# A change to a kernel

A Trainium2 kernel in raw Bass. Each change is traced through the code before it is run; then its result is given, and at the end why.

## The inputs

From the reference program:

~~~python
D_MODEL = 1024
BATCH = 1
SEQ = 256
DEPTH = 2
GRID_W = 64
N_BRANCH = 4
BRANCH_W = 256
HEAD_DIM = 64
ATT_HEADS = 4
ATT_KV_HEADS = 2
ATT_BLOCK = 128
ROPE_THETA = 10000.0
QK_EPS = 1e-6
RW_HEADS = 4
RW_DECAY_LORA = 64
RW_A_LORA = 64
RW_G_LORA = 128
RW_GN_EPS = 64e-5
RW_SIZES = (BRANCH_W, BRANCH_W, BRANCH_W, RW_DECAY_LORA, RW_DECAY_LORA, RW_A_LORA, RW_G_LORA)
RW_COLS = sum(RW_SIZES)
S5_GROUP = 16
S5_GROUPS = BRANCH_W // S5_GROUP
S5_STATE = 64
ML_HEADS = 4
ML_CHUNK = 64
ML_CONV_W = 5
IN_SIZES = (ATT_HEADS * HEAD_DIM, ATT_KV_HEADS * HEAD_DIM, ATT_KV_HEADS * HEAD_DIM, RW_COLS, BRANCH_W,
            2 * BRANCH_W, BRANCH_W, 2 * ML_HEADS, 2 * ML_HEADS, BRANCH_W)
IN_COLS = sum(IN_SIZES)
D_FF = 2816
N_EXPERTS = 8
TOP_K = 2
D_FF_EXPERT = 3584
N_DENSE = (DEPTH + 1) // 2
N_MOE = DEPTH // 2
ALPHA = (2 * DEPTH) ** 0.25
BETA = (8 * DEPTH) ** -0.25
LN_EPS = 1e-5
kernel_name = 'hybrid_gated_parallel_encoder'
~~~

The reference program's inputs, by name, type and shape:

~~~text
x: float32 [1, 256, 1024]
w_in: float32 [2, 1024, 2896]
b_in: float32 [2, 2896]
att_gq: float32 [2, 64]
att_gk: float32 [2, 64]
rw_mix: float32 [2, 2, 1088]
rw_w0: float32 [2, 2, 256]
rw_w2: float32 [2, 2, 64, 256]
rw_a0: float32 [2, 256]
rw_a2: float32 [2, 64, 256]
rw_g2: float32 [2, 128, 256]
rw_kk: float32 [2, 256]
rw_ka: float32 [2, 256]
rw_rk: float32 [2, 4, 64]
rw_ln_g: float32 [2, 256]
rw_ln_b: float32 [2, 256]
s5_lam_re: float32 [2, 2, 16, 64]
s5_lam_im: float32 [2, 2, 16, 64]
s5_log_dt: float32 [2, 2, 16]
s5_b_re: float32 [2, 16, 64, 16]
s5_b_im: float32 [2, 16, 64, 16]
s5_c_re: float32 [2, 2, 16, 16, 64]
s5_c_im: float32 [2, 2, 16, 16, 64]
s5_d: float32 [2, 256]
s5_glu_w: float32 [2, 256, 256]
s5_glu_b: float32 [2, 256]
ml_conv_w: float32 [2, 5, 512]
ml_conv_b: float32 [2, 512]
ml_ib: float32 [2, 2, 4]
ml_fb: float32 [2, 2, 4]
w_gate: float32 [2, 4, 1024, 1024]
b_gate: float32 [2, 4, 1024]
w_branch: float32 [2, 4, 256, 1024]
w_out: float32 [2, 1024, 1024]
ln1_g: float32 [2, 1024]
ln1_b: float32 [2, 1024]
ffn_w1: float32 [1, 1024, 2816]
ffn_w3: float32 [1, 1024, 2816]
ffn_w2: float32 [1, 2816, 1024]
moe_router: float32 [1, 1024, 8]
moe_w1: float32 [1, 8, 1024, 3584]
moe_w3: float32 [1, 8, 1024, 3584]
moe_w2: float32 [1, 8, 3584, 1024]
ln2_g: float32 [2, 1024]
ln2_b: float32 [2, 1024]
~~~

## The kernel

This version passes the check below. Parts that the changes do not touch are left out, as marked.

~~~python
from contextlib import ExitStack
import numpy as np
import concourse.bass as bass
from concourse import mybir
from concourse.alu_op_type import AluOpType as ALU
F32 = mybir.dt.float32
I32 = mybir.dt.int32
U32 = mybir.dt.uint32
ACT = mybir.ActivationFunctionType
AX = mybir.AxisListType.X
P = 128
T = 256
TT = T // P
D = 1024
KT = D // P
# ... lines 16 to 21 left out
DFF = 2816
# ... lines 23 to 33 left out
UNIT = 3 * KT * P
# ... lines 35 to 39 left out
FF_STEPS = DFF // P
FF_PAIRS = FF_STEPS // 2
# ... lines 42 to 50 left out
PV = {}
for _name, _n in [("b_in", NTILE), ("gqk", 3), ("mix", 18), ("w0", 4), ("a0", 2), ("kk", 2), ("ka", 2), ("rk", 2),
                  ("lng", 2), ("lnb", 2), ("lre", 16), ("lim", 16), ("ldt", 16), ("s5d", 2), ("glub", 2),
                  ("convw", 20), ("convb", 4), ("ifb", 1), ("bgate", 32)]:
    PV[_name] = (sum(n for _, n in PV.values()), _n)
NPV = sum(n for _, n in PV.values())
PM = {}
for _name, _n in [("a2", W), ("g2", W), ("w2", W), ("bre", 2 * P), ("bim", 2 * P), ("cre", 512), ("cim", 512),
                  ("glu", 2 * W), ("router", KT * NE)]:
    PM[_name] = (sum(n for _, n in PM.values()), _n)
NPM = sum(n for _, n in PM.values())
CO = {}
for _name, _n in [("trow", T), ("eps", 8), ("ones", P), ("ident", P), ("mean64", P), ("sum64", P), ("rot", P), ("cos", T), ("sin", T), ("cmask", 4 * CH),
# ... lines 64 to 66 left out
    CO[_name] = (sum(n for _, n in CO.values()), _n)
NCO = sum(n for _, n in CO.values())
EARLY = CO["ident"][0]
def constants():
    c = np.zeros((P, NCO), np.float32)
    def put(name, a):
        at, n = CO[name]
# ... lines 74 to 96 left out
    for d in range(2):
        for lev in range(6):
            s = 1 << lev
            pair = j // (2 * s) == i // (2 * s)
            lo, hi = (j, i) if d == 0 else (i, j)
            lm.append(pair & (lo // s % 2 == 0) & (hi // s % 2 == 1))
# ... lines 103 to 120 left out
def bc(ap, axis, n):
    a = ap.unsqueeze(axis)
    shape = list(a.shape)
    shape[axis] = n
    return a.to_broadcast(shape)
def encoder(nc, A):
    with ExitStack() as ctx:
# ... lines 128 to 131 left out
        banks = [ctx.enter_context(nc.psum_tensor(f"bank{i}", [P, 512], F32)) for i in range(8)]
# ... lines 133 to 135 left out
        xT = sb("xT", [P, KT, T])
# ... lines 137 to 144 left out
        ln_cols = sb("ln_cols", [P, 2 * DEPTH, 2, KT])
# ... lines 146 to 151 left out
        def area(at, *shape):
            n = int(np.prod(shape))
            assert at + n <= ARENA, (at, shape)
            v = arena[:, at:at + n]
            if len(shape) == 1:
                return v
            names = "abcde"[:len(shape)]
            return v.rearrange(f"p ({' '.join(names)}) -> p {' '.join(names)}", **dict(zip(names, shape)))
# ... lines 160 to 162 left out
        def V(name, k=0, n=1):
            at, _ = PV[name]
# ... lines 165 to 170 left out
        S = {n: sem(n) for n in (
            "bank_filled", "act_freed", "dve_freed", "act_step", "dve_step", "x_lo_loaded", "x_hi_loaded", "w0_loaded", "early_loaded", "cst_loaded", "pv_loaded", "pm_loaded", "pv2_loaded", "pm2_loaded",
            "lnp_loaded", "ln_cols_loaded", "xT_ready", "xT_ready_dve", "p_ready", "pads_zeroed", "unit_used", "stored",
            "at_qg", "at_sq", "at_rs", "at_qr", "at_v", "at_max", "at_exp", "at_p", "at_pT", "at_done",
            "rw_params", "rw_scaled", "rw_shift", "rw_th", "rw_tg", "rw_sg", "rw_ta", "rw_tw", "rw_gate", "rw_kk",
            "rw_sq", "rw_ss", "rw_bonus", "rw_V", "rw_cum", "rw_exp", "rw_feat", "rw_tok", "rw_M", "rw_CT", "rw_P",
            "rw_X", "rw_XT", "rw_Z", "rw_U", "rw_Y", "rw_S", "rw_yc", "rw_ysq", "rw_rs", "rw_done",
            "s5_par", "s5_mag", "s5_c", "s5_bu", "s5_rn", "s5_fr", "s5_cos", "s5_sin", "s5_prod", "s5_read", "s5_poly", "s5_th", "s5_g",
# ... lines 179 to 185 stand in the diff
            "wT_ready", "passes_ready", "ids_ready", "rank_moved",
            "ys_ready", "yT_turned", "ys_lo", "ys_hi",
            "z_filled", "z_init", "z_added", "selw_turned", "y_part", "xs_staged", "xg_gathered",
            "xg_moved", "part_filled")}
        slot_loaded = [sem(f"slot{i}_loaded") for i in range(RING)]
        extra_loaded = [sem(f"extra{i}_loaded") for i in range(EX_RING - RING)]
        issued = {}
        def inc(ins, name):
            issued[name] = issued.get(name, 0) + 1
            return ins.then_inc(S[name], 1)
        def stepper(eng, own):
            def step(ins, name=None, hold=True):
                name = name or own
                inc(ins, name)
                if hold:
                    eng.wait_ge(S[name], issued[name])
# ... lines 202 to 215 left out
        for L in range(DEPTH):
# ... lines 217 to 227 left out
            if L == 0:
                for s in range(FF_STEPS):
                    add_unit(("ff", s), A["ffn_up"][s].unsqueeze(1), (1, 2 * D))
# ... lines 231 to 285 left out
        merged = x_tok.rearrange("p a d -> p (a d)").rearrange("p (k t) -> p k t", k=KT)
# ... lines 287 to 297 left out
        def gates_done(L, br, k):
            return 16 * L + GATES.index((br, k)) + 1
        def sums_done(L, br, k):
            return 16 * L + 4 * BRANCHES.index(br) + k + 1
        extra = [area(UNIT * k, UNIT) for k in range(EX_RING - RING)]
        ln_gb = area(9216, 2, D)
# ... lines 304 to 312 stand in the diff
        ys_part, x_cols = area(14372, 2 * P), area(14628, TT, 2 * P)
        ys = area(12836, D)
        sel, selw, selwT = area(15396, TT, CAP), area(18640, TT, P), area(15780, T)
        ro = area(16036, 40, 16)
        logitsT = area(16800, T)
        CAPP = 96
        yT = area(17100, 2, KT, CAPP)
        z_sum = xT.rearrange("p k t -> p (k t)").rearrange("p (a d) -> p a d", a=TT)
# ... lines 321 to 324 left out
        def wait_xT(eng, call, tt, kt):
            if kt % 4 == 0 and not tt:
                eng.wait_ge(S["xT_ready"], 4 * (call - 1) + kt // 4 + 1)
            elif kt % 2 == 0 and tt:
                name, value = ("xT_ready", 4 * (call - 1) + 3) if kt < 4 else ("xT_ready_dve", 2 * (call - 1) + 1)
                eng.wait_ge(S[name], value + kt % 4 // 2)
        FILL_GATES = {0: (0, 3), 1: (1, 0), 2: (1, 1), 3: (1, 2), 4: (1, 3)}
        ROWS_LEVEL, TOKENS_LEVEL = 3, (1, 2)
# ... lines 333 to 339 stand in the diff
        FINAL_BANK = (4, 5, 7, 3)
        FIRST_GATHERS = ((0, (0, 1, 2, 3)), (1, (4, 5)), (7, (6, 7)))
        BLOCKS = EX_STEPS // EX_RING
        HIDDEN_BANK, HIDDEN_LAST = (0, 1, 0, 1, 0, 1, 4), (3, 3, 2, 2, 2, 2, 7)
        ACTIVE_H = ff_h.rearrange("p a b -> p (a b)")[:, 0:EX_RING * CAP].rearrange("p (a b) -> p a b", a=EX_RING)
# ... lines 345 to 354 left out
        def _(pe):
            releases = {}
            def open_bank(name, release, count=None, bank=None):
                n = len(jobs)
                releases[release] = count or releases.get(release, 0) + 1
                if bank is None:
# ... lines 361 to 363 left out
                job_at[name] = n % RB if bank is None else bank
# ... lines 365 to 369 left out
            def fill(ins, name=None):
                inc(ins, "bank_filled")
# ... lines 372 to 376 left out
            def transposed_x(call, ready, beside):
                for tt in range(TT):
                    for hf in range(2):
                        ready(tt, hf)
                        if tt and hf:
                            b = open_bank(("xT", call, tt, hf), "xT_ready_dve", 2 * call)
                        else:
                            b = open_bank(("xT", call, tt, hf), "xT_ready", 4 * (call - 1) + (4 if tt else hf + 1))
# ... lines 385 to 387 left out
                        fill(last, ("xT", call, tt, hf))
                    if tt == 0:
                        beside(0, range(0, 4))
                beside(0, range(4, KT))
                beside(1, range(KT))
            def project_first(tt, kts):
                w = unit_wait(pe, ("in", 1, 0))
                if tt == 0 and kts[0] == 0:
                    open_bank(("in", 1, 0), "p_ready", bank=6)
                for kt in kts:
                    wait_xT(pe, 2, tt, kt)
                    for j in range(2):
                        last = mm(banks[6][:, j * T + tt * P:j * T + (tt + 1) * P], w[:, j, kt * P:(kt + 1) * P],
                                  xT[:, kt, tt * P:(tt + 1) * P], start=(tt == kt == j == 0), stop=(kt == KT - 1),
# ... lines 402 to 405 left out
            def hidden_first(tt, kts):
                u0 = first_ff[0]
                for i in range(2):
                    if tt == 0 and kts[0] == 0:
                        pe.wait_ge(slot_loaded[i], 16 * slot_uses(u0 + i))
                    for g in range(2):
                        for kt in kts:
                            if i == g == 0:
                                wait_xT(pe, 1, tt, kt)
                            last = mm(banks[6 + i][:, g * T + tt * P:g * T + (tt + 1) * P],
                                      ring[:, i, (g * KT + kt) * P:(g * KT + kt + 1) * P],
                                      xT[:, kt, tt * P:(tt + 1) * P], start=(tt == kt == g == 0), stop=(kt == KT - 1),
                                      skip_group_check=True)
                    if tt:
                        inc(last, "h_filled")
                        unit_ends(("ff", i), "h_filled")
            def route_first(tt, kts):
                if tt == 0 and kts[0] == 0:
                    open_bank(("logits",), "dve_freed", bank=6)
                for kt in kts:
                    wait_xT(pe, 3, tt, kt)
                    for c in range(0, P, STRIP):
                        o = tt * P + c
                        last = mm(banks[6][c:c + STRIP, tt * NE:(tt + 1) * NE], xT[:, kt, o:o + STRIP],
                                  M("router", kt * NE, NE), start=(tt == kt == 0), stop=(kt == KT - 1),
# ... lines 431 to 433 left out
            def residual(bank, tt, hf, kind, first=True):
                for q in range(4):
                    for c in range(0, P, STRIP):
                        o = tt * P + c
                        last = mm(bank[c:c + STRIP, q * P:(q + 1) * P], xT[:, 4 * hf + q, o:o + STRIP], resid(kind),
                                  start=(first and q == 0), stop=False, skip_group_check=True)
                return last
            def project(L):
                j = 2 * L
                for k, (j0, n) in list(enumerate(IN_UNITS))[L:]:
# ... lines 444 to 448 left out
                    for i in range(n):
# ... lines 450 to 453 left out
                        for kt in range(KT):
                            if j == 0 and kt % 4 == 0:
                                pe.wait_ge(S[("x_lo_loaded", "x_hi_loaded")[kt // 4]], 16)
                            last = mm(b[:, (j % 2) * T:(j % 2 + 1) * T], w[:, i, kt * P:(kt + 1) * P], xT[:, kt, :],
                                      start=(kt == 0), stop=(kt == KT - 1))
# ... lines 459 to 461 left out
                        if i == n - 1:
                            if not bank_full:
                                inc(last, "unit_used")
# ... lines 465 to 682 left out
            def s5_read(L, n):
                d, half = n // 2, n % 2
# ... lines 685 to 687 left out
                for k in range(4):
                    for i in range(4):
                        col = (0, 1, 2, 2)[k]
                        last = mm(banks[6 + half][32 * i:32 * i + 32, 0:T],
                                  s5_cc[:, col, (d * S5T + half * 4 + i) * 32:(d * S5T + half * 4 + i + 1) * 32],
                                  s5_pr[k][:, i, :], start=(d == 0 and k == 0), stop=(d == 1 and k == 3),
                                  skip_group_check=True)
                inc(last, "s5_read")
# ... lines 696 to 762 left out
            def gate(L, br, k, halves=(0, 1), bank=None):
                name = ("gate", L, br, k)
                if 0 in halves:
                    unit_wait(pe, name)
                    open_bank(name, "mg_gate", bank=bank)
                w, b = stream[units[name]][2], banks[job_at[name]]
                for q in halves:
                    for kt in range(KT):
                        last = mm(two(b)[:, q, :], w[:, q, kt * P:(kt + 1) * P], xT[:, kt, :],
                                  start=(kt == 0), stop=(kt == KT - 1))
# ... lines 773 to 775 left out
            def branch(L, br, quarters, halves=(0, 1), bank=None):
# ... lines 777 to 779 left out
                for k in quarters:
                    if 0 in halves:
                        open_bank(("br", L, br, k), "mg_sum", bank=bank)
# ... lines 783 to 791 left out
            def out_residual(L):
                align(2 * 4)
                for k in range(4):
                    residual(open_bank(("out", L, k), "ln_z"), k // 2, k % 2, True)
            def out_projection(L):
                b = [banks[job_at["out", L, k]] for k in range(4)]
                for u in range(4):
# ... lines 799 to 803 left out
                    for c, k in order:
                        kt = 2 * u + c
                        last = mm(b[k][:, :], merged[:, kt, (k // 2) * P:(k // 2 + 1) * P],
                                  w[:, c, (k % 2) * 512:(k % 2 + 1) * 512], start=False, stop=(kt == KT - 1),
                                  skip_group_check=True)
                        if kt == KT - 1:
                            fill(last)
                    if u < 3:
                        inc(last, "unit_used")
                    unit_ends(("out", L, u), "unit_used" if u < 3 else "bank_filled")
            def all_banks_free():
                for n in range(max(0, len(jobs) - RB), len(jobs)):
# ... lines 816 to 841 stand in the diff
                h = lambda odd, tt: h_all[:, 2 * p + odd, tt * P:(tt + 1) * P]
                half = lambda odd, hf: w[:, odd, hf * 512:(hf + 1) * 512]
                sums, w_sums = h_sum[:, p % 2], up_sum[p % 2]
                sides = {"P1": (h(0, 0), half(0, 0)), "P2": (h(1, 0), half(1, 0)), "P3": (sums[:, 3], half(1, 1)),
                         "P4": (h(1, 1), w_sums[:, 3]), "P5": (sums[:, 0], w_sums[:, 0]),
# ... lines 847 to 858 stand in the diff
                    if end:
                        inc(last, "dn_part")
                if not end:
                    inc(last, "unit_used")
                unit_ends(("down", p), "dn_part" if end else "unit_used")
# ... lines 864 to 869 stand in the diff
                        pe.wait_ge(S["h_ready"], 2)
# ... lines 871 to 879 stand in the diff
                assert len(jobs) % RB == 0
                all_banks_free()
                z_start(range(0, 2))
                pe.wait_ge(S["ro_done"], 1)
                b = open_bank(("rank",), "dve_freed", bank=7)
# ... lines 885 to 890 left out
            def z_start(parts):
                for k in parts:
                    residual(banks[2 + k], k // 2, k % 2, False).then_inc(S["z_filled"], 1)
            def experts():
                h0 = FF_STEPS
                used_before["experts"] = issued["unit_used"]
                pe.wait_ge(S["sel_ready"], 1)
                for bank, kts in FIRST_GATHERS:
                    for k, kt in enumerate(kts):
                        last = gather(banks[bank], k * CAP, lambda tt, c: x_tok[:, tt, kt * P + c:kt * P + c + STRIP])
# ... lines 901 to 904 left out
                def turn_y(bank, at, src, dts):
                    for n, dt in enumerate(dts):
                        last = nc.tensor.transpose(bank[0:CAP, at + n * P:at + (n + 1) * P], src[:, dt, 0:CAP], ident)
                    return last
                def turn(bank, at, src):
                    for c in range(0, P, STRIP):
                        last = mm(bank[c:c + STRIP, at:at + P], src[:, c:c + STRIP], ident, start=True, stop=True)
                    return last
                def block(it, at, n):
                    loads = pe.snap(at * 16)
                    steps = pe.snap(at * EX_RING)
                    def hidden(s):
                        sem_, before = ex_loaded[s]
                        pe.wait_ge(sem_, loads + 16 * (before + 1))
                        pe.wait_ge(S["h_ready"], steps + (h0 + s - HIDDEN_LAST[s] + 1))
                        strips(ex_slot[s], xg, banks[HIDDEN_BANK[s]], n)
                    def down(s):
                        pe.wait_ge(S["h_ready"], steps + (h0 + s + 1))
                        for dt in range(KT):
# ... lines 924 to 960 left out
                with pe.Fori(0, passes) as ps:
                    for first, end in CLASSES:
                        with pe.Fori(first, end) as e:
                            it = pe.snap(ps * NE + e)
                            turn_selw(it + 1)
                            with pe.Fori(0, BLOCKS) as b:
                                block(it, pe.snap(it * BLOCKS + b), PLACES[first])
# ... lines 968 to 986 left out
            def gather(bank, at, cols):
                for tt in range(TT):
                    for c in range(0, P, STRIP):
                        last = mm(bank[c:c + STRIP, at:at + CAP], cols(tt, c), sel[:, tt, :], start=(tt == 0),
                                  stop=(tt == 1), skip_group_check=True)
                return last
            def strips(w, rhs, bank, n):
                for g in range(2):
                    for kt in range(KT):
                        for c in range(0, P, STRIP):
                            at = (g * KT + kt) * P + c
                            last = mm(bank[c:c + STRIP, g * CAP:g * CAP + n], w[:, at:at + STRIP], rhs[:, kt, 0:n],
                                      start=(kt == 0), stop=(kt == KT - 1), skip_group_check=True)
                last.then_inc(S["h_filled"], 1)
            for L in range(DEPTH):
# ... lines 1002 to 1009 left out
                for k in range(4):
                    if k >= 2:
                        pe.wait_ge(S["mg_sum"], sums_done(L, 3, k - 2))
                    branch(L, 3, (k,), bank=6 + k % 2)
# ... lines 1014 to 1028 left out
        def flat(a):
            return a.rearrange("p a b -> p (a b)")
        @block.scalar
        def _(act):
            step = stepper(act, "act_step")
            f = nc.scalar.activation
            def read_xT(call, parts):
                for tt, hf, ks in parts:
                    b = bank_of(act, ("xT", call, tt, hf))
                    for k in ks:
                        kt = 4 * hf + k
                        ins = f(xT[:, kt, tt * P:(tt + 1) * P], b[:, k * P:(k + 1) * P], ACT.Identity,
                                scale=ln_cols[:, call - 1, 0, kt:kt + 1], bias=ln_cols[:, call - 1, 1, kt:kt + 1])
                        if k == 3 or (tt and k == 1):
                            step(ins, "xT_ready", hold=False)
# ... lines 1044 to 1091 left out
            def s5_tables(L, part):
                q = lambda k: s5_q[:, k, :]
                if part == 0:
                    act.wait_ge(S["s5_par"], 3 * L + 1)
                    step(f(q(1), V("ldt", 0, 16), ACT.Exp), "s5_mag")
                if part == 1:
# ... lines 1098 to 1124 left out
            def rwkv(L):
# ... lines 1126 to 1141 left out
                for q in range(2):
                    b = bank_of(act, ("rwV", L, q))
                    step(nc.scalar.copy(rw_Vt[:, q, :, :].rearrange("p a b -> p (a b)"), b[:, 0:T]), "rw_V")
# ... lines 1145 to 1147 left out
                step(nc.scalar.copy(flat(rw_gate), b[:, :]), "rw_gate")
# ... lines 1149 to 1158 left out
                for lev in range(6):
                    if lev in TOKENS_LEVEL:
                        k = TOKENS_LEVEL.index(lev)
                        for dp in range(4):
                            b = bank_of(act, ("rwt", L, k, dp))
                            for odd in (0, 64):
                                for h in (0, 64):
                                    to = 64 - h if k else h
                                    ins = nc.scalar.copy((rw_Bt, rw_Kt)[k][to:to + 64, dp, odd // 64::2, :],
                                                         b[odd:odd + 64, 0:T].rearrange("p (c t) -> p c t", c=2)[:, :, h:h + 64])
                            step(ins, "rw_tok", hold=False)
                    for d in range(2):
# ... lines 1171 to 1174 left out
                        if lev == 5 and d == 0:
                            b = bank_of(act, ("rwZ", L, 0))
                            step(nc.scalar.copy(flat(rw_Z), b[:, 0:T]), "rw_Z", hold=False)
                        b = bank_of(act, ("rwP", L, lev, d))
                        step(nc.scalar.copy(flat(rw_P[:, 8 * d:8 * d + 8, :]), b[:, :]), "rw_P")
                    beside(L, lev)
                for s in range(NCH):
                    if s:
                        b = bank_of(act, ("rwZ", L, s))
                        step(nc.scalar.copy(flat(rw_Z), b[:, 0:T]), "rw_Z")
                    b = bank_of(act, ("rwU", L, s))
                    step(nc.scalar.copy(flat(rw_U), b[:, 0:T]), "rw_U")
# ... lines 1187 to 1202 left out
            def s5_end(L):
# ... lines 1204 to 1211 left out
                step(nc.scalar.copy(flat(at_v), b[:, 0:T]), "at_v")
# ... lines 1213 to 1219 left out
            def mlstm(L):
# ... lines 1221 to 1223 left out
                for tt in range(TT):
                    ins = nc.scalar.copy(ml_vt[:, tt, :, 0:HD],
# ... lines 1226 to 1259 left out
            def gate_hidden(s, i, n, bank, first=False, before=0):
                act.wait_ge(S["h_filled"], before + (s + 1))
                if not first:
                    act.wait_ge(S["h_ready"], before + (s - 1))
                f(ff_sl[:, i % 2, 0:n], bank[:, 0:n], ACT.Silu).then_inc(S["h_silu"], 1)
            def dense():
# ... lines 1266 to 1277 stand in the diff
                act.wait_ge(S["dn_part"], 1)
                step(nc.scalar.copy(dn_mix[3], banks[DOWN_BANK["P1"]][:, :]), "dn_copied", hold=False)
            def experts():
                act.wait_ge(S["xg_filled"], 3)
                bank, kts = FIRST_GATHERS[2]
                for k, kt in enumerate(kts):
                    f(xg[:, kt, :], banks[bank][:, k * CAP:(k + 1) * CAP], ACT.Identity, scale=ln_cols[:, 2, 0, kt:kt + 1],
                      bias=ln_cols[:, 2, 1, kt:kt + 1]).then_inc(S["xg_ready"], 1)
                act.wait_ge(S["z_filled"], 4)
                for k in range(4):
                    nc.scalar.copy(z_sum[:, k // 2, (k % 2) * 512:(k % 2 + 1) * 512], banks[2 + k][:, :])\
# ... lines 1289 to 1291 left out
                h0 = FF_STEPS
                with act.Fori(0, passes) as ps:
                    for e in range(NE):
# ... lines 1295 to 1297 left out
                        for s in range(EX_STEPS):
                            b = s // EX_RING
                            if s % EX_RING == 0:
                                if b or e:
                                    act.wait_ge(S["xg_gathered"], at + b)
                                nc.scalar.copy(x_cols, x_tok[:, :, 2 * P * b:2 * P * (b + 1)])\
                                    .then_inc(S["xs_staged"], 1)
                            gate_hidden(h0 + s, s, PLACES[e], banks[HIDDEN_BANK[s % EX_RING]], before=steps)
                    act.wait_ge(S["xg_gathered"], ps * (NE * BLOCKS) + NE * BLOCKS)
                act.wait_ge(S["yT_turned"], 1)
                nc.scalar.copy(ys[0:CAP, 0:512], banks[0][0:CAP, :]).then_inc(S["ys_lo"], 1)
# ... lines 1309 to 1334 left out
        def _(dve):
# ... lines 1336 to 1344 left out
            def rotate(L):
                for n, (a, m) in enumerate(((0, 2), (2, 1))):
                    b = bank_of(dve, ("rot", L, n))
                    step(tt_(at_t[:, a:a + m, :], b[:, 0:m * T].rearrange("p (a b) -> p a b", a=m),
                             bc(C("sin"), 1, m), ALU.mult), "dve_freed")
                step(tt_(at_qr, at_qg, bc(C("cos"), 1, 3), ALU.mult))
# ... lines 1351 to 1353 left out
            def attention(L):
# ... lines 1355 to 1359 left out
                for n in range(4):
# ... lines 1361 to 1363 left out
                    step(tt_(at_p[:, n, :, :], at_p[:, n, :, :], bc(sm, 2, T), ALU.mult), "at_p")
# ... lines 1365 to 1378 left out
            def s5_tables(L, part):
                q = lambda k: s5_q[:, k, :]
                if part == 0:
                    step(ts(q(0), V("lre", 0, 16), -1e-4, None, ALU.min), "s5_par")
                if part == 1:
# ... lines 1384 to 1388 left out
                    step(tt_(q(8), q(4), q(8), ALU.subtract))
                    step(ts(q(7), q(8), 2.0, None, ALU.mult))
                    step(ts(q(6), q(7), MAGIC, -MAGIC, ALU.add, ALU.add))
                    step(tt_(q(7), q(7), q(6), ALU.subtract))
# ... lines 1393 to 1400 left out
                if part == 2:
                    dve.wait_ge(S["s5_mag"], 4 * L + 4)
                    step(ts(q(14), q(2), -1.0, None, ALU.is_ge))
                    step(ts(q(15), q(5), 1.0, None, ALU.subtract))
                    step(tt_(q(13), q(13), q(15), ALU.subtract))
# ... lines 1406 to 1424 left out
                    step(tt_(q(21), q(21), q(22), ALU.subtract))
                    step(tt_(q(21), q(21), q(18), ALU.mult))
            def beside(L, lev):
# ... lines 1428 to 1443 left out
                if lev == ROWS_LEVEL:
                    dve.wait_ge(S["ml_ln"], L + 1)
                    step(stt(r[2], r[1], 0.0, r[2], ALU.min, ALU.subtract))
# ... lines 1447 to 1614 left out
            def s5_fraction(L, n):
                dve.wait_ge(S["s5_rn"], 4 * L + n + 1)
                step(tt_(flat(s5_fr), flat(s5_rn), flat(s5_fr), ALU.subtract), "s5_fr", hold=False)
            def s5(L):
                q = lambda k: s5_q[:, k, :]
                s5_fraction(L, 0)
                for n in range(4):
                    cos, sin = s5_cos[n % 2], s5_sin[n % 2]
                    d, half = n // 2, n % 2
                    lane = d * S5T + half * 4
# ... lines 1625 to 1627 left out
                    br, bi = (s5_bu[:, 4 * half:4 * half + 4, k, :] for k in range(2))
# ... lines 1629 to 1642 left out
                    step(tt_(s5_t2, s5_t2, s5_t1, ALU.subtract))
# ... lines 1644 to 1669 left out
            def mlstm(L):
# ... lines 1671 to 1684 left out
                def weights(h):
                    dve.wait_ge(S["ml_E"], 4 * L + h + 1)
                    dve.wait_ge(S["ml_S"], 4 * L + h + 1)
                    pair = lambda a: a.rearrange("p a b c -> p a (b c)")
                    step(tt_(pair(ml_W), pair(ml_E), bc(flat(ml_S[:, h % 2, :, :]), 1, 2), ALU.mult), "ml_W")
# ... lines 1690 to 1717 left out
            def read_xT(call):
                b = bank_of(dve, ("xT", call, 1, 1))
                for k in range(4):
                    kt = 4 + k
                    ins = ts(xT[:, kt, P:2 * P], b[:, k * P:(k + 1) * P], ln_cols[:, call - 1, 0, kt:kt + 1],
                             ln_cols[:, call - 1, 1, kt:kt + 1], ALU.mult, ALU.add)
                    if k % 2:
                        step(ins, "xT_ready_dve", hold=False)
# ... lines 1726 to 1736 left out
            def down_mix(k):
                P_ = lambda name: banks[DOWN_BANK[name]][:, :]
                u2, u3, u4, p1 = dn_mix
                c = lambda n: dn_sum[:, n, :]
                if k == 0:
                    dve.wait_ge(S["dn_copied"], 1)
                    dve.wait_ge(S["dn_part"], 2)
                    step(tt_(c(0), p1, P_("P2"), ALU.add), hold=False)
                    dve.wait_ge(S["dn_part"], 3)
                    step(tt_(u2, p1, P_("P6"), ALU.add))
                if k == 1:
                    dve.wait_ge(S["dn_part"], 4)
                    step(tt_(u4, u2, P_("P5"), ALU.add))
                    dve.wait_ge(S["dn_part"], 5)
                    step(tt_(c(1), u4, P_("P3"), ALU.add))
                if k == 2:
                    dve.wait_ge(S["dn_part"], 6)
                    step(tt_(u3, u2, P_("P7"), ALU.add))
                    dve.wait_ge(S["dn_part"], 7)
                    step(tt_(c(2), u3, P_("P4"), ALU.add), hold=False)
# ... lines 1757 to 1760 left out
            def norm(k, sums, scale, name=None):
                for tt in range(TT):
                    for hf in range(2):
                        if k == 1 and tt == 0:
                            down_mix(hf)
                        step(nc.vector.bn_stats(ln_bs[:, tt, hf, :], sums(tt, hf)), hold=hf == 1)
# ... lines 1767 to 1769 left out
                    if k == 3:
                        dve.wait_ge(S["lnp_loaded"], 16)
                        for hf in range(2):
                            o = slice(hf * 512, (hf + 1) * 512)
                            step(stt(x_tok[:, tt, o], sums(tt, hf), ln_mv[:, tt, 0:1], ln_gb[:, 0, o], ALU.subtract,
# ... lines 1775 to 1777 left out
                    for hf in range(2):
                        o = slice(hf * 512, (hf + 1) * 512)
                        if k == 3:
                            step(stt(x_tok[:, tt, o], x_tok[:, tt, o], ln_rstd[:, tt:tt + 1], ln_gb[:, 1, o], ALU.mult,
                                     ALU.add), "ln_done", hold=False)
# ... lines 1783 to 1810 stand in the diff
                t = lambda k: up_sum[p % 2][:, k]
                a11, a21, a12, a22 = (h_all[:, 2 * p + odd, tt * P:(tt + 1) * P] for odd in range(2) for tt in range(2))
                s_ = lambda k: h_sum[:, p % 2, k]
                step(tt_(t(2), b22, b12, ALU.subtract), hold=False)
                step(tt_(s_(2), a11, a21, ALU.subtract), hold=False)
                step(tt_(s_(0), a21, a22, ALU.add), hold=False)
                step(tt_(t(0), b12, b11, ALU.subtract))
                step(tt_(s_(1), s_(0), a11, ALU.subtract), hold=False)
# ... lines 1819 to 1851 stand in the diff
                        dve.wait_ge(*down_done(p))
                        down_sums(p + 2)
                    if p == S5_TABLES_AT[0]:
                        dve.wait_ge(S["pv2_loaded"], 16)
                        params(1)
                    if p in S5_TABLES_AT:
# ... lines 1858 to 1864 left out
            def router():
# ... lines 1866 to 1875 left out
                e8 = bc(C("e8"), 1, 2)
                tt_(w2_(R(6)), e8, bc(ix[:, :, 0], 2, NE), ALU.is_equal)
                step(tt_(w2_(R(7)), e8, bc(ix[:, :, 1], 2, NE), ALU.is_equal))
                step(tt_(R(0), R(6), R(7), ALU.add), "ro_done")
                step(tt_(R(4)[:, 0:2], m[:, :, 1], m[:, :, 0], ALU.subtract), "ro_diff")
# ... lines 1881 to 1894 left out
            def route_weights():
                R = lambda k: ro[:, k, :]
                w2_ = lambda a: a.rearrange("p (t e) -> p t e", t=2)
                tt_(w2_(R(8)), w2_(R(6)), bc(R(5)[:, 0:2], 2, NE), ALU.mult)
                step(tt_(w2_(R(9)), w2_(R(7)), bc(R(5)[:, 2:4], 2, NE), ALU.mult))
# ... lines 1900 to 1904 left out
            def order_experts():
                step(stt(key, counts, float(NE), C("tie"), ALU.mult, ALU.add))
                step(tt_(scratch, bc(key, 1, NE), bc(key, 2, NE), ALU.is_gt))
                step(nc.vector.tensor_reduce(place, scratch, AX, ALU.add))
                step(tt_(at_place, bc(C("turn"), 2, NE), bc(place, 1, NE), ALU.is_equal))
                step(tt_(scratch, at_place, bc(counts, 1, NE), ALU.mult))
                step(nc.vector.tensor_reduce(in_place, scratch, AX, ALU.add))
            def count_passes():
                over = flat(ro[:, 20:22, :])[:, 0:3 * NE]
                step(tt_(over.rearrange("p (k e) -> p k e", k=3), bc(in_place, 1, 3),
# ... lines 1915 to 1918 left out
            def order_columns():
                w2_ = lambda a: a.rearrange("p (t e) -> p t e", t=2)
                big = flat(ro[:, 20:28, :]).rearrange("p (t a e) -> p t a e", t=2, a=NE)
                step(tt_(scratch, at_place, bc(C("e8"), 1, NE), ALU.mult))
                step(nc.vector.tensor_reduce(ro[:, 32, 0:NE], scratch, AX, ALU.add))
                step(cp(ex_id[:, :], ro[:, 32, 0:NE]), "ids_ready", hold=False)
                for dst, src in ((rank9, ro[:, 10, :]), (choice9, ro[:, 0, :]), (weight9, ro[:, 8, :])):
                    step(tt_(big, bc(at_place, 1, 2), bc(w2_(src), 2, NE), ALU.mult))
                    step(nc.vector.tensor_reduce(dst[:, :, 0:NE], big, AX, ALU.add))
                later = flat(ro[:, 20:23, :]).rearrange("p (t e k) -> p t e k", t=2, e=NE)
                step(tt_(later, bc(rank9[:, :, 0:NE], 3, 3),
                         bc(C("places").rearrange("p (k e) -> p e k", k=3), 1, 2), ALU.is_ge))
                step(nc.vector.tensor_reduce(w2_(ro[:, 33, :]), later, AX, ALU.add))
                step(tt_(w2_(ro[:, 33, :]), w2_(ro[:, 33, :]), bc(C("skip"), 1, 2), ALU.mult))
# ... lines 1933 to 1935 left out
                step(ts(rank9[:, :, NE:NE + 1], rank9[:, :, 0:1], PASS, None, ALU.subtract))
            def experts():
                h0 = FF_STEPS
# ... lines 1939 to 1949 left out
                def expert(it, e):
# ... lines 1951 to 1953 left out
                    for s in range(EX_STEPS):
                        b, i = s // EX_RING, s % EX_RING
                        bank = banks[HIDDEN_BANK[i]]
                        dve.wait_ge(S["h_silu"], steps + (h0 + s + 1))
# ... lines 1958 to 1963 left out
                        tt_(ACTIVE_H[:, i, 0:PLACES[e]], ff_sl[:, s % 2, 0:PLACES[e]],
                            bank[:, CAP:CAP + PLACES[e]], ALU.mult)\
                            .then_inc(S["h_ready"], 1)
# ... lines 1967 to 1980 left out
                        if b == BLOCKS - 1:
                            dve.wait_ge(S["xg_ready"], KT * it + 2 * KT)
# ... lines 1983 to 1999 left out
                for n, (bank, kts) in enumerate(FIRST_GATHERS[0:2]):
                    dve.wait_ge(S["xg_filled"], n + 1)
                    for k, kt in enumerate(kts):
                        normed(xg, kt, banks[bank][:, k * CAP:(k + 1) * CAP]).then_inc(S["xg_ready"], 1)
                dve.wait_ge(S["xg_ready"], KT)
# ... lines 2005 to 2011 left out
                with dve.Fori(0, passes) as ps:
                    for e in range(NE):
                        expert(dve.snap(ps * NE + e), e)
                    ts(rank9, rank9, PASS, None, ALU.subtract).then_inc(S["rank_moved"], 1)
# ... lines 2016 to 2021 left out
            for part in range(3):
# ... lines 2023 to 2046 left out
        def _(sp):
            def load(u, end=None):
                _, src, dst = stream[u]
# ... lines 2050 to 2053 left out
            first = stream[0][2]
            sp.dma_start(xT[:, 0:4, :], A["xT"][:, 0:4, :]).then_inc(S["x_lo_loaded"], 16)
            sp.dma_start(first[:, 0, :], A["w_in"][0, 0]).then_inc(S["w0_loaded"], 16)
            sp.dma_start(xT[:, 4:KT, :], A["xT"][:, 4:KT, :]).then_inc(S["x_hi_loaded"], 16)
            sp.dma_start(first[:, 1, :], A["w_in"][0, 1]).then_inc(slot_loaded[0], 16)
# ... lines 2059 to 2097 left out
        def _(pool):
# ... lines 2099 to 2131 left out
    flat = cols.reshape(-1)
# ... lines 2133 to 2227 left out
~~~

## The check

Each version is built for the chip and then run in the instruction-level simulator with its race detector on. The run must end, and the outputs must be finite and agree with the reference within bounds. A version can fail by a data race, a semaphore race, a deadlock, NaN or inf, wrong values, a read of memory that it has not written, or a refusal by the build. The simulator fills memory that was never written with NaN and refuses most reads of bytes that still belong to an earlier tile.

## Change 1, to the kernel above

~~~diff
--- before.py
+++ after.py
@@ -179,7 +179,7 @@
             "s5_glu", "s5_done",
             "ml_conv", "ml_tanh", "ml_qk", "ml_f", "ml_ln", "ml_rows", "ml_col", "ml_v", "ml_S", "ml_D", "ml_E",
             "ml_W", "ml_em", "ml_h", "ml_done", "ml_o", "ml_stored", "ml_G",
-            "x_sums", "up_first", "up_copied", "dn_copied", "up_sums", "up_freed", "gate_summed", "dn_sums", "dn_part",
+            "dn_copied", "dn_sums", "dn_part",
             "mg_gate", "mg_sum", "mg_done", "ln_sum", "ln_sd", "ln_z", "ln_z2", "ln_done", "h_filled", "h_silu",
             "h_ready", "y_lo", "y_hi",
             "ro_done", "ro_diff", "ro_exp", "sel_ready", "xg_filled", "xg_ready", "sc_filled",
@@ -304,9 +304,8 @@
         ln_bs, ln_mv, ln_rstd = area(11264, TT, 2, 6), area(11288, TT, 2), area(11292, TT)
         ff_sl, ff_h = area(11300, 2, T), area(11812, 4, T)
         up_sum = [area(9216, 4, 512), area(12836, 4, 512)]
-        x_sum, h_all = area(7168, 4, 4, P), area(1536, FF_STEPS, T)
+        h_all = area(1536, FF_STEPS, T)
         h_sum = area(0, 2, 4, P)
-        up_mix = area(14884, 8, P)
         dn_sum = area(7168, 4, 512)
         dn_mix = [area(12836 + 512 * k, 512) for k in range(4)]
         xg, xg_next = area(12836, KT, CAP), area(13604, KT, CAP)
@@ -333,7 +332,7 @@
         S5_BU_AT, S5_READ_AT, S5_ANGLE_AT = 1, {6: 0, 8: 1, 10: 2}, {1: 0, 3: 1, 5: 2, 7: 3}
         S5_TABLES_AT, S5_WEIGHTS_AT = (0, 2, 4), 6
         BRANCH_DONE = [("at_done", 4), ("rw_done", 1), ("s5_done", 1), ("ml_done", 1)]
-        UP_BANKS = ((0, 1, 4), (2, 3, 5))
+        UP_BANKS = (0, 1, 2, 3)
         DOWN_BANK = {"P1": 0, "P2": 4, "P3": 6, "P4": 5, "P5": 7, "P6": 1, "P7": 2}
         DOWN_FIRST = ("P1", "P2", "P4", "P5", "P6", "P3", "P7")
         DOWN_LAST = ("P1", "P2", "P6", "P5", "P3", "P7", "P4")
@@ -816,26 +815,13 @@
                     pe.wait_ge(S[jobs[n][0]], jobs[n][1])
             def hidden(n):
                 w = unit_wait(pe, ("ff", n))[:, 0, :]
-                a, b, first = (banks[k] for k in UP_BANKS[n % 2])
-                if n >= 4:
-                    pe.wait_ge(S["up_freed"], n - 3)
-                def product(out, left, right):
-                    for k in range(4):
-                        last = mm(out, left[:, k * P:(k + 1) * P], right[:, k, :], start=(k == 0), stop=(k == 3))
-                    return last
-                quarter = lambda g, half: w[:, (2 * g + half) * 512:(2 * g + half + 1) * 512]
-                x = lambda half, tt: xT[:, 4 * half:4 * half + 4, tt * P:(tt + 1) * P]
-                at = lambda bank, k: bank[:, k * P:(k + 1) * P]
-                sums = up_sum[n % 2]
-                inc(product(at(first, 0), quarter(0, 0), x(0, 0)), "up_first")
-                product(at(a, 0), quarter(0, 1), x(1, 0))
-                pe.wait_ge(S["x_sums"], 1)
-                product(at(b, 0), quarter(1, 1), x_sum[:, 3])
-                pe.wait_ge(S["up_sums"], n - 1)
-                product(at(b, 1), sums[:, 0], x_sum[:, 0])
-                product(at(a, 1), sums[:, 1], x_sum[:, 1])
-                product(at(b, 2), sums[:, 2], x_sum[:, 2])
-                inc(product(at(a, 2), sums[:, 3], x(1, 1)), "h_filled")
+                if n >= 6:
+                    pe.wait_ge(S["h_ready"], n - 3)
+                for g in range(2):
+                    for kt in range(KT):
+                        last = mm(banks[UP_BANKS[n % 4]][:, g * T:(g + 1) * T], w[:, (g * KT + kt) * P:(g * KT + kt + 1) * P],
+                                  xT[:, kt, :], start=(kt == 0), stop=(kt == KT - 1))
+                inc(last, "h_filled")
                 unit_ends(("ff", n), "h_filled")
             def down(p):
                 w = unit_wait(pe, ("down", p))
@@ -847,12 +833,12 @@
                          "P6": (sums[:, 1], w_sums[:, 1]), "P7": (sums[:, 2], w_sums[:, 2])}
                 end = p == FF_PAIRS - 1
                 if p == 0:
-                    pe.wait_ge(S["up_freed"], FF_STEPS - 3)
+                    pe.wait_ge(S["h_ready"], FF_STEPS - 1)
                 for k, name in enumerate(DOWN_LAST if end else DOWN_FIRST):
                     if k == 2:
                         pe.wait_ge(S["dn_sums"], p + 1)
-                    if p == 0 and name == "P7":
-                        pe.wait_ge(S["up_freed"], FF_STEPS - 2)
+                    if p == 0 and name == "P6":
+                        pe.wait_ge(S["h_ready"], FF_STEPS)
                     left, right = sides[name]
                     last = mm(banks[DOWN_BANK[name]][:, :], left, right,
                               start=(p == 0 and name in ("P1", "P6", "P7")), stop=end, skip_group_check=True)
@@ -864,6 +850,8 @@
             def dense():
                 assert len(jobs) % RB == 0 and first_ff[0] % RING == 0
                 all_banks_free()
+                residual(banks[DOWN_BANK["P2"]], 0, 0, 0)
+                residual(banks[DOWN_BANK["P4"]], 1, 0, 0)
                 for n in range(2, FF_STEPS):
                     hidden(n)
                     if n == 3:
@@ -871,9 +859,6 @@
                         residual(banks[DOWN_BANK["P3"]], 0, 1, 0)
                         residual(banks[DOWN_BANK["P3"]], 1, 1, 2, first=False)
                         residual(banks[DOWN_BANK["P5"]], 1, 1, 0)
-                pe.wait_ge(S["up_copied"], FF_STEPS - 2)
-                residual(banks[DOWN_BANK["P2"]], 0, 0, 0)
-                residual(banks[DOWN_BANK["P4"]], 1, 0, 0)
                 for p in range(FF_PAIRS):
                     down(p)
             def router():
@@ -1266,12 +1251,7 @@
                 for n in range(2):
                     gate_hidden(n, n, T, banks[6 + n], first=True)
                 for n in range(2, FF_STEPS):
-                    act.wait_ge(S["up_first"], n - 1)
-                    act.wait_ge(S["up_freed"], n - 2)
-                    step(nc.scalar.copy(up_mix[:, 7, :], banks[UP_BANKS[n % 2][2]][:, 0:P]), "up_copied", hold=False)
-                    act.wait_ge(S["gate_summed"], n - 1)
-                    act.wait_ge(S["h_ready"], n - 1)
-                    f(ff_sl[:, n % 2, :], flat(up_mix[:, 0:2, :]), ACT.Silu).then_inc(S["h_silu"], 1)
+                    gate_hidden(n, n, T, banks[UP_BANKS[n % 4]])
                 act.wait_ge(S["pv2_loaded"], 16)
                 s5_tables(1, 0)
                 s5_tables(1, 1)
@@ -1783,28 +1763,10 @@
                         else:
                             step(ts(x_tok[:, tt, o], sums(tt, hf), ln_mv[:, tt, 0:1], ln_rstd[:, tt:tt + 1], ALU.subtract,
                                     ALU.mult), name, hold=False)
-            def x_sums():
-                b11, b12, b21, b22 = (xT[:, 4 * half:4 * half + 4, tt * P:(tt + 1) * P] for half in range(2)
-                                      for tt in range(2))
-                t = lambda k: x_sum[:, k]
-                dve.wait_ge(S["xT_ready"], 4)
-                dve.wait_ge(S["xT_ready_dve"], 2)
-                step(tt_(t(2), b22, b12, ALU.subtract), hold=False)
-                step(tt_(t(0), b12, b11, ALU.subtract))
-                step(tt_(t(1), b22, t(0), ALU.subtract))
-                step(tt_(t(3), b21, t(1), ALU.subtract), "x_sums", hold=False)
             def loaded(key):
                 u = units[key]
                 dve.wait_ge(slot_loaded[u % RING], 16 * slot_uses(u))
                 return stream[u][2]
-            def up_sums(n):
-                w = loaded(("ff", n))[:, 0, :]
-                a11, a12, a21, a22 = (w[:, 512 * k:512 * (k + 1)] for k in range(4))
-                s_ = lambda k: up_sum[n % 2][:, k]
-                step(tt_(s_(2), a11, a21, ALU.subtract), hold=False)
-                step(tt_(s_(0), a21, a22, ALU.add))
-                step(tt_(s_(1), s_(0), a11, ALU.subtract))
-                step(tt_(s_(3), a12, s_(1), ALU.subtract), "up_sums", hold=False)
             def down_sums(p):
                 w = loaded(("down", p))
                 b11, b12, b21, b22 = (w[:, odd, hf * 512:(hf + 1) * 512] for odd in range(2) for hf in range(2))
@@ -1819,33 +1781,14 @@
                 step(tt_(t(1), b22, t(0), ALU.subtract))
                 step(tt_(s_(3), a12, s_(1), ALU.subtract), hold=False)
                 step(tt_(t(3), b21, t(1), ALU.subtract), "dn_sums", hold=False)
-            def up_mixed(n):
-                dve.wait_ge(S["h_filled"], n + 1)
-                a, b, _ = (banks[k] for k in UP_BANKS[n % 2])
-                part = lambda bank, k, m=1: bank[:, k * P:(k + m) * P]
-                pair = lambda bank, k: part(bank, k, 2).rearrange("p (a t) -> p a t", a=2)
-                dve.wait_ge(S["up_copied"], n - 1)
-                step(tt_(up_mix[:, 0:3:2, :], bc(up_mix[:, 7, :], 1, 2), pair(a, 0), ALU.add))
-                step(tt_(up_mix[:, 3:5, :], bc(up_mix[:, 2, :], 1, 2), pair(b, 1), ALU.add))
-                step(tt_(up_mix[:, 1, :], up_mix[:, 3, :], part(a, 2), ALU.add), "gate_summed", hold=False)
-                step(tt_(up_mix[:, 5:7, :], bc(up_mix[:, 4, :], 1, 2), pair(b, 0), ALU.add), "up_freed", hold=False)
             def dense():
-                x_sums()
-                for n in range(2, 4):
-                    up_sums(n)
-                for n in range(2):
+                for n in range(FF_STEPS):
+                    bank = banks[6 + n if n < 2 else UP_BANKS[n % 4]]
                     dve.wait_ge(S["h_silu"], n + 1)
-                    tt_(h_all[:, n, :], ff_sl[:, n % 2, :], banks[6 + n][:, T:2 * T], ALU.mult).then_inc(S["h_ready"], 1)
-                for n in range(2, FF_STEPS):
-                    up_mixed(n)
-                    if n + 2 < FF_STEPS:
-                        up_sums(n + 2)
-                    else:
+                    tt_(h_all[:, n, :], ff_sl[:, n % 2, :], bank[:, T:2 * T], ALU.mult).then_inc(S["h_ready"], 1)
+                    if n >= FF_STEPS - 2:
                         dve.wait_ge(S["h_ready"], 2 * (n + 3 - FF_STEPS))
                         down_sums(n + 2 - FF_STEPS)
-                    dve.wait_ge(S["up_freed"], n - 1)
-                    dve.wait_ge(S["h_silu"], n + 1)
-                    tt_(h_all[:, n, :], ff_sl[:, n % 2, :], flat(up_mix[:, 5:7, :]), ALU.mult).then_inc(S["h_ready"], 1)
                 dve.wait_ge(S["h_ready"], FF_STEPS)
                 for p in range(FF_PAIRS):
                     if p + 2 < FF_PAIRS:
~~~

### Trace

1. The hunks in order.
 - The semaphore list drops `x_sums`, `up_first`, `up_copied`, `up_sums`, `up_freed` and `gate_summed`.
 - The arena drops `x_sum` (7168..9216) and `up_mix` (14884..15908). `h_all` stays at 1536..7168.
 - `UP_BANKS` becomes four single banks 0, 1, 2, 3.
 - PE `hidden(n)` now does 16 full matmuls into one bank, with a wait on `h_ready` from n=6.
 - PE `down(0)` changes its bank waits to `h_ready`, and the second moves from P7 to P6.
 - PE `dense` seeds banks 4 and 5 at its start, and the late seeding goes.
 - ACT `dense` calls `gate_hidden` for every n.
 - DVE loses `x_sums`, `up_sums` and `up_mixed`. Its `dense` is one loop of products, with `down_sums` after the product for n=20 and n=21.

2. Does the new product compute the same numbers? The old weight offset was `(2 * g + half) * 512 + k * P`, which equals `(g * 8 + 4 * half + k) * 128`. The new offset is `(g * KT + kt) * P` with kt = 4*half + k, the same column. The largest end is (8+7+1)*128 = 2048, the width 2*D of the unit. The output is [128, 256] for `xT[:, kt, :]`, and g=0 fills columns 0:256, g=1 256:512, exactly one 2 KiB bank of fp32. `hidden_first` uses the same order, so g=0 is the gate half.

3. The second group (g=1) begins with `start=True` in the bank that holds finished g=0 sums. The Trainium skill's PSUM page says such a start clears written bits over the bank, not data. g=0 receives no further accumulation, so its sums remain. `project` packs two groups into one bank with the same flags.

4. Bank reuse by `hidden`. n=2 and 3 take banks 2 and 3, n=4 and 5 take 0 and 1, all first uses after `all_banks_free()`. n=6 takes bank 2 and waits `h_ready` >= 3. The DVE product for n=2 is the third increment, and it follows the silu of n=2 through `dve.wait_ge(S["h_silu"], n + 1)`. A middle trip, n=13, takes bank 1 and waits 10, which is the product of n=9. The last, n=21, takes bank 1 and waits 18, the product of n=17. Both readers of each bank are covered.

5. ACT side. `gate_hidden(s=n)` waits `h_filled` >= n+1 and `h_ready` >= n-1. For n=2, slot 0 of `ff_sl` was read by product 0, and the wait is 1. For n=21, slot 1 was read by product 19, the 20th increment, and the wait is 20. The removed `up_first`, `gate_summed` and `up_freed` waits guarded only `up_mix` and the third banks. The PE may run ahead to n+1..n+3, but in other banks, so no two engines meet in one bank.

6. DVE side. Products 0 and 1 read banks 6 and 7, columns T:2T. From n=2 they read `UP_BANKS[n % 4]`, the same bank PE and ACT use. Each has one PSUM and one SBUF input, which is legal. The write into `h_all` at n=0 is no longer preceded by the waits of `x_sums`. It still follows silu 0, which follows `h_filled` 1, which follows every `wait_xT` of `hidden_first`.

7. Could the early seeds hit a busy bank 4 or 5? They stand directly after `all_banks_free()`, which waits for the release of each of the last RB jobs. RB and the job list are in left-out lines, but the assertion `len(jobs) % RB == 0` stands, and the old hidden(3) wrote bank 5 on the strength of that same call; old hidden(4) wrote bank 4 likewise. Their source is `xT[:, 0:4]` of both token halves. `wait_xT(pe, 1, tt, kt)` for tt=0 kt=0 and for tt=1 kt=0, 2 waits `xT_ready` 1, 3 and 4 on the PE itself before this point. The matrix `resid(0)` is the one used at n==3; its definition is left out.

8. Do the seeds survive until `down`? From there to down(0) the PE writes banks 0 to 3 and, after `pe.wait_ge(S["h_ready"], 2)`, banks 6 and 7. Nothing starts a group in banks 4 or 5. `down` uses `start` only for P1, P6 and P7 (banks 0, 1, 2), so P2 and P4 add on top of their seeds.

9. The first writes of `down(0)`. P1 takes bank 0, last used by n=20, so 21 products are needed; the wait is FF_STEPS - 1 = 21. P2, P4 and P5 are in banks 4, 5 and 7, untouched by hidden units 2..21. P6 takes bank 1, last used by n=21, and the wait is now 22 under the name P6. P3 is bank 6. P7 takes bank 2, last used by n=18, released by 19, long past. The order in `DOWN_FIRST` puts P6 before P7, so moving the wait loses nothing. All of `h_all` is complete for p=10.

10. The DVE tail. At n=20 the product is issued, then `h_ready` >= 2 is awaited and `down_sums(0)` reads `h_all` 0 and 1. At n=21 the wait is 4 and `down_sums(1)` reads 2 and 3. These are completed writes. Its targets `up_sum[0]` at 9216..11264 and `up_sum[1]` at 12836..14884 had PE readers from `up_sums` before; those readers are gone, so the lost waits have no object left. `h_sum` at 0..1024 stays below `h_all`.

11. Is there a cycle? DVE in `down_sums(0)` waits for the load of unit down 0, whose slot is freed by an earlier `ff` unit via `h_filled`. The PE reaches hidden(21) with only `h_ready` 18, so it does not need the DVE past n=17. down(0) then needs `h_ready` 21 before P1, and `dn_sums` 1 before P4; both come from n=20. P6 needs product 21, which needs silu 21 and `h_filled` 22, already issued. No circle appears.

12. Slot release. The DVE no longer reads an `ff` slot, and `unit_ends(("ff", n), "h_filled")` follows the last matmul on the PE. The Trainium skill states matmuls complete in program order, so that increment covers all reads. The counts are unchanged: 2 + 20 = 22 for `h_filled`, `h_silu` and `h_ready`, so the experts' `h0 = FF_STEPS` holds.

13. Leftover names. No printed line uses a removed semaphore or `x_sum` or `up_mix` after the change. `dn_sum` and `dn_mix` keep their places; `dn_mix[3]`, inside `up_sum[1]`, is written after `dn_part` 1, which follows all of down(9). Left-out lines could mention a removed name, which cannot be seen here.

14. Weighing. The riskiest new access is the seeding of banks 4 and 5 ahead of the hidden loop, closed by `all_banks_free()` and by the absence of any other start there. The next is P6 into bank 1, closed by the wait for `FF_STEPS`. The forecast is that this version runs and agrees with the reference.

Verdict before the run: it passes the check (chance of passing: 92 in 100).

### Result

The version passed the check. It also gave the right result on a Trainium2 chip.

## Why change 1 passed

A near version failed with a data race:

~~~text
PsumBankConflict: PSUM bank conflict (core 0): Activation READ(bank1) and the earlier PE WRITE(bank1) both use PSUM bank 1, partitions 0-31, and nothing orders them: the earlier instruction is PE instruction #1875 and engine Activation is only synchronized with PE instructions through #1870.
Prior Instruction I-2279 :  PE Matmult out=[dt.float32@bank1_set:[[512, 128], [1, 512]]] in=[dt.float32@arena_set+9728:[[19328, 128], [1, 512]], dt.float32@arena_set+128:[[19328, 128], [1, 128]]] start_tensor_calc=True stop_tensor_calc=False tile_size=(128, 128) tile_position=(0, 0) 
[cut]
~~~

From that version to this one:

~~~diff
--- before.py
+++ after.py
@@ -838,5 +838,5 @@
                     if k == 2:
                         pe.wait_ge(S["dn_sums"], p + 1)
-                    if p == 0 and name == "P7":
+                    if p == 0 and name == "P6":
                         pe.wait_ge(S["h_ready"], FF_STEPS)
                     left, right = sides[name]
~~~

The tightest place is the handover from the hidden units to `down(0)`. `UP_BANKS` is now (0, 1, 2, 3), so n=20 uses bank 0 and n=21 bank 1. ACT reads the gate half there and DVE the other half.

`DOWN_BANK` puts P1 in bank 0 and P6 in bank 1. The wait for `FF_STEPS - 1` = 21 covers only products 0 to 20. `dn_sums` 1 adds nothing for n=21, since DVE issues `down_sums(0)` before product 21. The line that keeps bank 1 right is `if p == 0 and name == "P6":` with its wait for 22: product 21 follows silu 21 through `h_silu`.

The near version had that wait at P7, the seventh name in `DOWN_FIRST`, while P6 is the fifth. The message reports PE #1875 writing bank 1, with Activation synchronized through #1870. P1, P2, P4, P5, P6 make five, so #1870 is likely the last matmul of hidden(21). The operands at arena+128 and arena+9728 are `sums[:, 1]` and `w_sums[:, 1]`, P6's pair for p=0. The ACT read is likely silu 21.

The rule comes from the message and from the Trainium skill's PSUM page: two engines on one bank and quadrant must be ordered. Its harm on a chip in the near version is not run.

The trace in hindsight. Step 9 decided it: P6 takes bank 1 after n=21, waits for 22, and stands before P7. Steps 4 and 5 rightly close reuse inside the loop.

Step 7 is false in "old hidden(4) wrote bank 4 likewise". The old `UP_BANKS[0]` was (0, 1, 4), so hidden(2) first wrote bank 4 on the strength of `all_banks_free()`; hidden(4) also waited for `up_freed` 1. The conclusion about the seeds stands.

Step 7 rested on the left-out RB, job list and `resid`, step 11 on the left-out ring order, step 13 on left-out uses of removed names. The simulator pass settles these for the built kernel, and the separate chip run gave the right result.

To carry over. When a change reassigns PSUM banks between two phases, take each first write of the next phase in issue order, name the last reader of that bank, and check that the wait covering that reader stands before that write, not before a later one.
